# A change to a kernel

A Trainium2 kernel in Tile. Each change is traced through the code before it is run; then its result is given, and at the end why.

## The inputs

From the reference program:

~~~python
D_MODEL = 2048
BATCH = 1
SEQ = 512
DEPTH = 1
GRID_W = 64
CTX_LEN = 256
N_MIXERS = 3
N_MOD = 6
EPS = 1e-6
NEG_INF = -1e30
D_FF = 5632
FFN_CONV = 3
CHUNK = 128
A_WIDTH = 2 * D_MODEL
A_GROUPS = 16
NA_HEADS = 16
NA_HEAD_DIM = D_MODEL // NA_HEADS
NA_KH_MAX = 8
NA_KW = 16
RNN_WIDTH = D_MODEL
RNN_HEADS = 16
RNN_HEAD_DIM = RNN_WIDTH // RNN_HEADS
RNN_CONV = 4
RG_C = 8.0
N_A_LAYERS = (DEPTH + N_MIXERS - 1) // N_MIXERS
N_B_LAYERS = (DEPTH + N_MIXERS - 2) // N_MIXERS
N_C_LAYERS = (DEPTH + N_MIXERS - 3) // N_MIXERS
kernel_name = 'hybrid_interleaved_diffusion_block'
_drawn_inputs = setup_inputs
def setup_inputs(seed: int = 0) -> dict:
    key = jax.random.key(seed)
    ks = iter(jax.random.split(key, 32))
    def nrm(shape, scale):
        return jax.random.normal(next(ks), shape, jnp.float32) * scale
    D = D_MODEL
    nA, nB, nC = N_A_LAYERS, N_B_LAYERS, N_C_LAYERS
    a0 = jax.random.uniform(next(ks), (nC, 2, RNN_WIDTH), jnp.float32, 0.9, 0.999)
    s = a0 ** (1.0 / RG_C)
    c_lam = jnp.log(s) - jnp.log1p(-s)
    return {
        'x': nrm((BATCH, SEQ, D), 1.0),
        'c': nrm((BATCH, D), 1.0),
        'ctx': nrm((BATCH, CTX_LEN, D), 1.0),
        'c_ctx': nrm((D,), 1.0),
        'ada_w': nrm((DEPTH, D, N_MOD * D), D ** -0.5),
        'ada_b': nrm((DEPTH, N_MOD * D), 0.02),
        'norm_g': 1.0 + nrm((DEPTH, 2, D), 0.05),
        'ffn_w_up': nrm((DEPTH, D, 2 * D_FF), D ** -0.5),
        'ffn_conv_w': nrm((DEPTH, FFN_CONV, 2 * D_FF), FFN_CONV ** -0.5),
        'ffn_conv_b': nrm((DEPTH, 2 * D_FF), 0.02),
        'ffn_w_down': nrm((DEPTH, D_FF, D), D_FF ** -0.5),
        'a_w_in': nrm((nA, D, 2 * A_WIDTH), D ** -0.5),
        'a_g_v': 1.0 + nrm((nA, A_WIDTH), 0.05),
        'a_w_s': nrm((nA, A_GROUPS, CHUNK, CHUNK), CHUNK ** -0.5),
        'a_b_s': nrm((nA, A_GROUPS, CHUNK), 0.1),
        'a_w_out': nrm((nA, A_WIDTH, D), A_WIDTH ** -0.5),
        'b_w_qkv': nrm((nB, D, 3 * D), D ** -0.5),
        'b_rpb': nrm((nB, NA_HEADS, 2 * NA_KH_MAX - 1, 2 * NA_KW - 1), 0.2),
        'b_w_out': nrm((nB, D, D), D ** -0.5),
        'c_w_in': nrm((nC, D, 2 * RNN_WIDTH), D ** -0.5),
        'c_conv_w': nrm((nC, RNN_CONV, RNN_WIDTH), RNN_CONV ** -0.5),
        'c_conv_b': nrm((nC, RNN_WIDTH), 0.02),
        'c_w_gate': nrm((nC, 2, 2, RNN_HEADS, RNN_HEAD_DIM, RNN_HEAD_DIM), RNN_HEAD_DIM ** -0.5),
        'c_b_gate': nrm((nC, 2, 2, RNN_HEADS, RNN_HEAD_DIM), 0.1),
        'c_lam': c_lam,
        'c_w_out': nrm((nC, RNN_WIDTH, D), RNN_WIDTH ** -0.5),
        'final_g': 1.0 + nrm((D,), 0.05),
    }
def setup_inputs(seed=0):
    import zlib
    import numpy as np
    out = dict(_drawn_inputs(seed))
    spreads = {}
    factors = {'ffn_conv_b': 5.166}
    for name, (base, spread) in spreads.items():
        noise = np.random.default_rng([zlib.crc32(name.encode()), seed]).standard_normal(out[name].shape)
        drawn = base * np.exp(spread * noise) if base else spread * noise
        out[name] = jnp.asarray(drawn.astype(out[name].dtype))
    for name, factor in factors.items():
        out[name] = (out[name] * factor).astype(out[name].dtype)
    return out
~~~

## The kernel

This version passes the check below.

~~~python
from contextlib import ExitStack
import concourse.bass as bass
import concourse.tile as tile
from concourse import mybir
from concourse.masks import make_identity
F32 = mybir.dt.float32
F32R = mybir.dt.float32r
AF = mybir.ActivationFunctionType
ALU = mybir.AluOpType
P = 128
T = 512
D = 2048
ND = D // P
NT = T // P
AW = 4096
FF = 5632
NFC = FF // 512
EPS = 1e-6
LOOK = 2
HT = T // 2
PACE, HEAD, KEEP = 1.95, -1.0, 8
PIECES = ((1, 0, 1), (2, 0, 1), (3, 0, 1), (0, 0, 2), (1, 1, 2), (2, 1, 3), (3, 1, 3), (4, 1, 4),
          (5, 1, 5), (6, 1, 6), (7, 1, 8), (0, 2, 10), (1, 2, 12), (2, 3, 16), (3, 3, 16), (4, 4, 16),
          (5, 5, 16), (6, 6, 16), (7, 8, 16), (0, 10, 16), (1, 12, 16))
def build(tc, ctx, x, xT, cvec, adaT, ada_b, norm_g, w_in, g_v, w_sT, b_s, w_out,
          w_up, conv, w_down, final_g, outT):
    nc = tc.nc
    PSUM = bass.MemoryType.PSUM
    const = ctx.enter_context(tc.tile_pool(name="const", bufs=1))
    blk = ctx.enter_context(tc.tile_pool(name="blk", bufs=70))
    raw = ctx.enter_context(tc.tile_pool(name="raw", bufs=6))
    wpool = ctx.enter_context(tc.tile_pool(name="wpool", bufs=3))
    tmp = ctx.enter_context(tc.tile_pool(name="tmp", bufs=2))
    spat = ctx.enter_context(tc.tile_pool(name="spat", bufs=1))
    small = ctx.enter_context(tc.tile_pool(name="small", bufs=1))
    ps = ctx.enter_context(tc.tile_pool(name="ps", bufs=8, space=PSUM))
    def blk_t(dt=F32):
        return blk.tile([P, T], dt, tag="b", name="b")
    def tmp_t():
        return tmp.tile([P, T], F32, tag="t", name="t")
    def bank():
        return ps.tile([P, 512], F32, tag="p", name="p")
    def mm(out, lhsT, rhs, first, last):
        nc.tensor.matmul(out, lhsT, rhs, start=first, stop=last)
    def mm3(out, sh, sl, mh, ml, first, last):
        mm(out, sh, mh, first, False)
        mm(out, sh, ml, False, False)
        mm(out, sl, mh, False, last)
    def split(hi, lo, src):
        nc.scalar.activation(hi, src, AF.Copy)
        nc.vector.tensor_sub(lo, src, hi.bitcast(F32))
    ident = const.tile([P, P], F32, name="ident")
    make_identity(nc, ident)
    ones = const.tile([P, P], F32, name="ones")
    nc.vector.memset(ones, 1.0)
    eps = const.tile([P, 1], F32, name="eps")
    nc.vector.memset(eps, EPS)
    ident_r = const.tile([P, P], F32R, name="ident_r")
    nc.scalar.activation(ident_r, ident, AF.Copy)
    m = const.tile([P, 96], F32, name="m")
    m2 = const.tile([P, 2, 96], F32, name="m2")
    A = const.tile([P, 2, ND], F32, name="A")
    ssv = const.tile([P, NT, 8], F32, name="ssv")
    ssx = const.tile([P, NT, 4], F32, name="ssx")
    rv = const.tile([P, NT], F32, name="rv")
    state = {}
    def load_cb():
        c4 = blk_t()[0:4, :]
        nc.sync.dma_start(out=c4, in_=cvec.rearrange("o (j i) -> (o j) i", i=T))
        nc.scalar.activation(c4, c4, AF.Silu)
        ch, cl = blk_t(F32R)[0:4, :], blk_t(F32R)[0:4, :]
        split(ch, cl, c4)
        cb = spat.tile([P, D], F32, tag="s", name="cb")
        banks = [bank() for _ in range(4)]
        for a in range(4):
            sel = ident_r[0:4, a:a + 1].to_broadcast([4, P])
            mm(banks[a], sel, ch, True, False)
            mm(banks[a], sel, cl, False, True)
        state["cb"] = cb
        return [lambda a=a: nc.scalar.activation(cb[:, a * T:(a + 1) * T], banks[a], AF.Copy) for a in range(4)]
    def reload_cb():
        cb = spat.tile([P, D], F32, tag="s", name="cb")
        nc.sync.dma_start(out=cb, in_=cvec.to_broadcast([P, D]))
        nc.scalar.activation(cb, cb, AF.Silu)
        state["cb"] = cb
    def wload(src3, a, w):
        r = raw.tile([P, 1024], F32, tag="r", name="r")[:, :a * w]
        nc.sync.dma_start(out=r.rearrange("p (a w) -> p a w", a=a), in_=src3)
        return r
    def wsplit(src):
        w = src.shape[-1]
        h = wpool.tile([P, 1024], F32R, tag="h", name="wh")[:, :w]
        l = wpool.tile([P, 1024], F32R, tag="l", name="wl")[:, :w]
        split(h, l, src)
        return h, l
    def ada_load(j):
        return [wload(adaT[j * P:(j + 1) * P, b * 1024:(b + 1) * 1024].unsqueeze(1), 1, 1024) for b in range(2)]
    def ada_dot(j, b, r):
        nc.vector.scalar_tensor_tensor(r[b], r[b], 1.0, state["cb"][:, b * 1024:(b + 1) * 1024],
                                       op0=ALU.mult, op1=ALU.mult, accum_out=m2[:, b, j:j + 1])
    def finish_ada(js):
        nc.vector.tensor_add(m[:, js], m2[:, 0, js], m2[:, 1, js])
        nc.vector.tensor_add(m[:, js], m[:, js], bvec[:, js])
    def scale_col(i, d):
        j = (1 + 3 * i) * ND + d
        nc.vector.scalar_tensor_tensor(A[:, i, d:d + 1], m[:, j:j + 1], 1.0, ng[:, i, d:d + 1],
                                       op0=ALU.add, op1=ALU.mult)
    def rstd_cols(ss, n, w, out=None):
        def st():
            return small.tile([P, NT], F32, tag="st", name="st", bufs=6)[:, :w]
        s, v, r = st(), st(), st()
        out = r if out is None else out
        nc.scalar.activation(s, ss, AF.Sqrt, bias=eps[:, 0:1], scale=1.0 / n)
        nc.vector.tensor_scalar(v, ss, 1.0 / n, EPS, op0=ALU.mult, op1=ALU.add)
        nc.vector.reciprocal(r, s)
        nc.vector.scalar_tensor_tensor(s, r, -0.5, r, op0=ALU.mult, op1=ALU.mult)
        nc.vector.tensor_mul(s, s, v)
        nc.vector.scalar_tensor_tensor(out, s, 1.5, r, op0=ALU.add, op1=ALU.mult)
        return out
    def sum_cols(tiles, w):
        p = bank()
        for n in range(w):
            ts = slice(n * P, (n + 1) * P)
            for i, t in enumerate(tiles):
                mm(p[:, n:n + 1], t[:, ts], ones[:, 0:1], i == 0, i == len(tiles) - 1)
        return p[:, :w]
    def spread(r, w):
        p = bank()
        for n in range(w):
            mm(p[:, n * P:(n + 1) * P], r[:, n:n + 1].to_broadcast([P, P]), ident, True, True)
        return p[:, :w * P]
    def norm_out(i, src, d):
        t = tmp_t()
        j = 3 * i * ND + d
        nc.scalar.activation(t, src, AF.Identity, bias=m[:, j:j + 1], scale=A[:, i, d:d + 1])
        hi, lo = blk_t(F32R), blk_t(F32R)
        split(hi, lo, t)
        return hi, lo
    first = len(nc.cur_bb.bb.instructions)
    cb_copies = load_cb()
    bvec = const.tile([P, 96], F32, name="bvec")
    ng = const.tile([P, 2, ND], F32, name="ng")
    xt = {}
    def x_load(n):
        for q in range(4):
            xt[n, q] = blk_t()
            nc.sync.dma_start(out=xt[n, q], in_=x[n * P:(n + 1) * P, q * T:(q + 1) * T])
    x_load(0)
    ada_next = [ada_load(0), ada_load(ND)]
    nc.sync.dma_start(out=bvec, in_=ada_b)
    nc.sync.dma_start(out=ng, in_=norm_g)
    w0 = [wload(w_in[0:P, AW + c:AW + c + 1024].unsqueeze(1), 1, 1024) for c in (2048, 3072)]
    for n in range(1, NT):
        x_load(n)
    rx = [None] * NT
    nh, nl = [None] * ND, [None] * ND
    def x_squares(n, q):
        j = tmp_t()
        if n > 1 or q % 2:
            nc.vector.scalar_tensor_tensor(j, xt[n, q], 1.0, xt[n, q], op0=ALU.mult, op1=ALU.mult,
                                           accum_out=ssx[:, n, q:q + 1])
        else:
            nc.scalar.activation(j, xt[n, q], AF.Square, accum_out=ssx[:, n, q:q + 1])
    def scale_x(n, q):
        nc.vector.tensor_scalar(xt[n, q], xt[n, q], rx[n], None, op0=ALU.mult)
    def x_rstd(n):
        ssum = small.tile([P, 1], F32, tag="ss1", name="ss1")
        nc.vector.tensor_reduce(ssum, ssx[:, n, :], axis=mybir.AxisListType.X, op=ALU.add)
        r = small.tile([P, 1], F32, tag="rx", name="rx", bufs=NT)
        rx[n] = rstd_cols(ssum, D, 1, r)
        scale_x(n, 0)
    def turn(p, n, d):
        nc.tensor.transpose(p, xt[n, d // 4][:, (d % 4) * P:(d % 4 + 1) * P], ident)
    def mod_cols(d):
        finish_ada(slice(d, ND + d + 1, ND))
        scale_col(0, d)
    for q in range(4):
        x_squares(0, q)
        cb_copies[q]()
    x_rstd(0)
    nh[0], nl[0] = blk_t(F32R), blk_t(F32R)
    vb, turned = {}, {}
    def x_turn(n):
        turned[n] = bank()[:, :P]
        turn(turned[n], n, 0)
    def x_norm(n):
        ns = slice(n * P, (n + 1) * P)
        t = tmp_t()[:, :P]
        nc.scalar.activation(t, turned[n], AF.Identity, bias=m[:, 0:1], scale=A[:, 0, 0:1])
        split(nh[0][:, ns], nl[0][:, ns], t)
    x_turn(0)
    for j in (0, ND):
        for b in range(2):
            ada_dot(j, b, ada_next[j // ND])
    mod_cols(0)
    w0s = [[wpool.tile([P, 1024], F32R, tag=k, name="w" + k) for k in "hl"] for _ in range(2)]
    def w0_split(c):
        cs = slice((c % 2) * T, (c % 2 + 1) * T)
        split(w0s[c // 2][0][:, cs], w0s[c // 2][1][:, cs], w0[c // 2][:, cs])
    w0_split(0)
    x_norm(0)
    w0_split(1)
    for q in range(4):
        x_squares(1, q)
    w0_split(2)
    w0_split(3)
    fresh = []
    def x_evac():
        while fresh:
            n, cg, p = fresh.pop(0)
            vb[n, cg] = blk_t()
            nc.scalar.activation(vb[n, cg], p, AF.Copy)
    for n in range(NT):
        ns = slice(n * P, (n + 1) * P)
        more = n + 1 < NT
        if more:
            x_rstd(n + 1)
            if n + 2 < NT:
                for q in range(4):
                    x_squares(n + 2, q)
        done = []
        for c in range(4):
            if more and n and c == 2:
                x_turn(n + 1)
            h, l = w0s[c // 2]
            cs = slice((c % 2) * T, (c % 2 + 1) * T)
            p = bank()
            mm3(p, nh[0][:, ns], nl[0][:, ns], h[:, cs], l[:, cs], True, True)
            done.append((n, 4 + c, p))
        if more and not n:
            x_turn(1)
        fresh += done
        if n == 0:
            x_evac()
        if more:
            x_norm(n + 1)
            x_evac()
    def produce_steps(d):
        def load():
            ada_next[:] = [ada_load(d), ada_load(ND + d)]
        def dot(i, b):
            return lambda: ada_dot(i * ND + d, b, ada_next[i])
        def make():
            mod_cols(d)
            p = bank()
            for n in range(NT):
                turn(p[:, n * P:(n + 1) * P], n, d)
            nh[d], nl[d] = norm_out(0, p, d)
        def scales(d=d):
            for n in range(NT):
                scale_x(n, d // 4 + 1)
        steps = [dot(0, 0), dot(0, 1), dot(1, 0), dot(1, 1), make]
        if d % 4 == 2 and d < 12:
            steps.append(scales)
        return load, steps
    gv = const.tile([P, AW // P], F32, name="gv")
    cw = const.tile([P, 4, 2 * FF // P], F32, name="cw")
    fg = const.tile([P, ND], F32, name="fg")
    def late_consts():
        nc.sync.dma_start(out=gv, in_=g_v)
        nc.sync.dma_start(out=cw, in_=conv)
        nc.sync.dma_start(out=fg, in_=final_g)
    deferred = []
    def pop(k=1):
        for _ in range(k):
            if deferred:
                deferred.pop(0)()
    units = []
    def v_evac(n, cg, p, first, last):
        def f():
            if first:
                vb[n, cg] = blk_t()
                nc.scalar.activation(vb[n, cg], p, AF.Copy)
                return
            b = vb[n, cg]
            nc.vector.tensor_add(b, p, b)
            if last:
                nc.scalar.activation(b, b, AF.Gelu_apprx_tanh)
                j = tmp_t()
                nc.vector.scalar_tensor_tensor(j, b, 1.0, b, op0=ALU.mult, op1=ALU.mult,
                                               accum_out=ssv[:, n, cg:cg + 1])
        return f
    def v_prep(cg, k0, k1, kk, a):
        def f():
            return wsplit(wload(w_in[kk * P:(kk + a) * P, AW + cg * 512:AW + (cg + 1) * 512]
                                .rearrange("(a p) c -> p a c", p=P), a, 512))
        return f
    def v_comp(cg, k0, k1, kk, a):
        def f(w):
            h, l = w
            while any(nh[k] is None for k in range(kk, kk + a)):
                step()
            if kk == k0:
                state["vp"] = [bank() for _ in range(NT)]
            for n in range(NT):
                ts = slice(n * P, (n + 1) * P)
                for i in range(a):
                    k = kk + i
                    cs = slice(i * 512, (i + 1) * 512)
                    mm3(state["vp"][n], nh[k][:, ts], nl[k][:, ts], h[:, cs], l[:, cs],
                        k == k0, k == k1 - 1)
            if kk + a == k1:
                for n in range(NT):
                    deferred.append(v_evac(n, cg, state["vp"][n], k0 == 0, k1 == ND))
                pop(4)
        return f
    steps = []
    def step():
        steps.pop(0)()
    for d in range(1, ND):
        load, st = produce_steps(d)
        steps += [load] + st
    all_steps = len(steps)
    widths = []
    V0 = None
    for cg, k0, k1 in PIECES:
        if (cg, k0) == (3, 3):
            V0 = len(units)
        for kk in range(k0, k1, 2):
            a = min(2, k1 - kk)
            widths.append(a)
            units.append((v_prep(cg, k0, k1, kk, a), v_comp(cg, k0, k1, kk, a), None))
    V1 = len(units)
    def half_prep(src, k2):
        def f():
            return wsplit(wload(src(k2).rearrange("(a p) c -> p a c", p=P), 2, 512))
        return f
    yt = [None] * 32
    def rv_make():
        ss = small.tile([P, NT], F32, tag="ss", name="ss")
        nc.vector.tensor_reduce(ss, ssv, axis=mybir.AxisListType.X, op=ALU.add)
        rstd_cols(ss, AW, NT, rv)
    def sp_load(cg):
        wst = small.tile([P, 2, P], F32, tag="wst", name="wst")
        nc.sync.dma_start(out=wst, in_=w_sT[:, 2 * cg:2 * cg + 2, :])
        bst = small.tile([P, 2, P], F32, tag="bst", name="bst")
        nc.sync.dma_start(out=bst, in_=b_s[:, 2 * cg:2 * cg + 2, :].to_broadcast([P, 2, P]))
        state["wst"], state["bst"] = wst, bst
    def sp_prep(cg, c4):
        if cg == 0 and c4 == 0:
            state["sp"] = spat.tile([P, D], F32R, tag="s", name="sp")
        sp = state["sp"]
        s2, vh, vl = sp[:, :2 * P], sp[:, T:2 * T], sp[:, 2 * T:3 * T]
        if c4 % 2 == 0:
            split(s2[:, :P], s2[:, P:], state["wst"][:, c4 // 2, :])
        for n in range(NT):
            ns = slice(n * P, (n + 1) * P)
            v = vb[n, cg][:, c4 * P:(c4 + 1) * P]
            nc.scalar.activation(vh[:, ns], v, AF.Copy, scale=rv[:, n:n + 1])
            nc.vector.scalar_tensor_tensor(vl[:, ns], v, rv[:, n:n + 1], vh[:, ns].bitcast(F32),
                                           op0=ALU.mult, op1=ALU.subtract)
    def sp_comp(cg, c4):
        sp = state["sp"]
        s2, vh, vl = sp[:, :2 * P], sp[:, T:2 * T], sp[:, 2 * T:3 * T]
        gt = blk_t()
        gcol = gv[:, cg * 4 + c4:cg * 4 + c4 + 1]
        for b in range(2):
            p = bank()
            for n in (2 * b, 2 * b + 1):
                ns = slice(n * P, (n + 1) * P)
                o = p[:, (n % 2) * 2 * P:(n % 2 + 1) * 2 * P]
                mm(o, vh[:, ns], s2, True, False)
                mm(o, vl[:, ns], s2, False, True)
            p4 = p.rearrange("p (n a q) -> p n a q", n=2, a=2)
            g3 = gt[:, b * 2 * P:(b + 1) * 2 * P].rearrange("p (n q) -> p n q", n=2)
            nc.vector.scalar_tensor_tensor(
                g3, p4[:, :, 0, :], gcol, state["bst"][:, c4 // 2:c4 // 2 + 1, :].to_broadcast([P, 2, P]),
                op0=ALU.mult, op1=ALU.add)
            nc.vector.scalar_tensor_tensor(g3, p4[:, :, 1, :], gcol, g3, op0=ALU.mult, op1=ALU.add)
        state["gate", cg, c4] = gt
    def u_evac(cg, c4, p):
        def f():
            u = tmp_t()
            nc.scalar.activation(u, p, AF.Gelu_apprx_tanh)
            gt = state["gate", cg, c4]
            nc.vector.tensor_mul(gt, u, gt)
            yt[cg * 4 + c4] = gt
        return f
    def u_comp(cg, k2):
        def f(w):
            h, l = w
            if k2 == 0:
                if cg == 0:
                    pop(9)
                    rv_make()
                sp_load(cg)
                state["up"] = [bank() for _ in range(4)]
            if 3 <= k2 < 7:
                sp_comp(cg, k2 - 3)
            for c4 in range(4):
                for a in range(2):
                    k = 2 * k2 + a
                    cs = slice(a * 512 + c4 * P, a * 512 + (c4 + 1) * P)
                    mm3(state["up"][c4], h[:, cs], l[:, cs], nh[k], nl[k], k == 0, k == ND - 1)
            if k2 == ND // 2 - 1:
                for c4 in range(4):
                    deferred.append(u_evac(cg, c4, state["up"][c4]))
        return f
    for cg in range(8):
        src = lambda k2, cg=cg: w_in[k2 * 256:(k2 + 1) * 256, cg * 512:(cg + 1) * 512]
        for k2 in range(ND // 2):
            after = (lambda cg=cg, k2=k2: sp_prep(cg, k2 - 2)) if 2 <= k2 < 6 else None
            units.append((half_prep(src, k2), u_comp(cg, k2), after))
    O0 = len(units)
    ht = [None] * ND
    sacc = {}
    def sq_acc(key, d, ts=slice(0, T)):
        sq = (blk_t() if d == ND - 1 else tmp_t())[:, ts]
        nc.scalar.activation(sq, ht[d][:, ts], AF.Square)
        if key not in sacc:
            sacc[key] = blk_t()
            nc.vector.tensor_copy(sacc[key][:, ts], sq)
        elif d == ND - 1:
            sacc[key, ts.start] = sq
        else:
            nc.vector.tensor_add(sacc[key][:, ts], sacc[key][:, ts], sq)
    KH = 28
    def o_add(d, p, ts=slice(0, T)):
        nc.vector.scalar_tensor_tensor(ht[d][:, ts], p, m[:, 2 * ND + d:2 * ND + d + 1], ht[d][:, ts],
                                       op0=ALU.mult, op1=ALU.add)
    def y_split(k):
        yh, yl = blk_t(F32R), blk_t(F32R)
        split(yh, yl, yt[k])
        return yh, yl
    def o_wload(ps_, k):
        return wload(w_out[k * P:(k + 1) * P, ps_ * 1024:(ps_ + 1) * 1024].unsqueeze(1), 1, 1024)
    def o_prep(ps_, k):
        def f():
            w = o_wload(ps_, k)
            if k == 20:
                for d in range(ps_ * 8, ps_ * 8 + 8):
                    ht[d] = blk_t()
                    nc.sync.dma_start(out=ht[d], in_=xT[d * P:(d + 1) * P, :])
            return y_split(k) + wsplit(w)
        return f
    def o_comp(ps_, k):
        k1 = KH if ps_ else 32
        def f(w):
            yh, yl, h, l = w
            if k == 0:
                state["op"] = [bank() for _ in range(8)]
            for i in range(8):
                cs = slice(i * P, (i + 1) * P)
                mm3(state["op"][i], h[:, cs], l[:, cs], yh, yl, k == 0, k == k1 - 1)
            if k == k1 - 1:
                for i in range(8):
                    o_add(ps_ * 8 + i, state["op"][i])
                    if ps_ == 0:
                        deferred.append(lambda d=i: sq_acc("2", d))
        return f
    held = {}
    def o_hold(k):
        def f():
            w = o_wload(1, k)
            y = y_split(k)
            hl = []
            for c in range(2):
                h, l = blk_t(F32R), blk_t(F32R)
                split(h, l, w[:, c * T:(c + 1) * T])
                hl.append((h, l))
            held[k] = y, hl
        return f
    def half(th):
        return slice(th * HT, (th + 1) * HT)
    def oh_comp(th, i):
        def f(w):
            ts = half(th)
            p = bank()[:, ts]
            for k in range(KH, 32):
                (yh, yl), hl = held[k]
                h, l = hl[i // 4]
                cs = slice((i % 4) * P, (i % 4 + 1) * P)
                mm3(p, h[:, cs], l[:, cs], yh[:, ts], yl[:, ts], k == KH, k == 31)
            o_add(8 + i, p, ts)
            sq_acc("2", 8 + i, ts)
            if th == 1:
                if i == 1:
                    n_sum(0)
                if i == 3:
                    n_spread(0)
                pop(2)
        return f
    for k in range(32):
        units.append((o_prep(0, k), o_comp(0, k), None))
    for k in range(KH):
        units.append((o_prep(1, k), o_comp(1, k), o_hold(k + 4) if k >= KH - 4 else None))
    for th in range(2):
        for i in range(8):
            units.append((lambda: None, oh_comp(th, i), None))
    n2h, n2l = [None] * ND, [None] * ND
    nstat, n2r = {}, {}
    made = [0, 0]
    def n_sum(th):
        ts = half(th)
        nstat[th] = rstd_cols(sum_cols([sacc["2"][:, ts], sacc["2", ts.start]], 2), D, 2)
    def n_tile(th, d):
        ts = half(th)
        def f():
            if th == 0:
                scale_col(1, d)
                n2h[d], n2l[d] = blk_t(F32R), blk_t(F32R)
            t = tmp_t()[:, :HT]
            nc.vector.tensor_mul(t, n2r[th], ht[d][:, ts])
            j = 3 * ND + d
            nc.scalar.activation(t, t, AF.Identity, bias=m[:, j:j + 1], scale=A[:, 1, d:d + 1])
            split(n2h[d][:, ts], n2l[d][:, ts], t)
            made[th] += 1
        return f
    def n_spread(th):
        n2r[th] = spread(nstat[th], 2)
        for d in range(ND):
            deferred.append(n_tile(th, d))
    gated = {}
    def conv_evac(fc, i, vpart, p):
        ct = vpart * (FF // P) + fc * 4 + i
        def f():
            t = blk_t() if not vpart else tmp_t()
            nc.scalar.activation(t, p, AF.Identity, bias=cw[:, 3, ct:ct + 1], scale=cw[:, 1, ct:ct + 1])
            nc.vector.scalar_tensor_tensor(t[:, 1:], p[:, :T - 1], cw[:, 0, ct:ct + 1], t[:, 1:],
                                           op0=ALU.mult, op1=ALU.add)
            nc.vector.scalar_tensor_tensor(t[:, :T - 1], p[:, 1:], cw[:, 2, ct:ct + 1], t[:, :T - 1],
                                           op0=ALU.mult, op1=ALU.add)
            if not vpart:
                nc.scalar.activation(t, t, AF.Silu)
                state["g", fc, i] = t
            else:
                nc.vector.tensor_mul(t, t, state["g", fc, i])
                gh, gl = blk_t(F32R), blk_t(F32R)
                split(gh, gl, t)
                gated[fc, i] = (gh, gl)
        return f
    def f_comp(fc, vpart, k2):
        def f(w):
            h, l = w
            if k2 == 0:
                state["fp"] = [bank() for _ in range(4)]
            for i in range(4):
                for a in range(2):
                    k = 2 * k2 + a
                    cs = slice(a * 512 + i * P, a * 512 + (i + 1) * P)
                    mm3(state["fp"][i], h[:, cs], l[:, cs], n2h[k], n2l[k], k == 0, k == ND - 1)
            if k2 == ND // 2 - 1:
                for i in range(4):
                    deferred.append(conv_evac(fc, i, vpart, state["fp"][i]))
        return f
    def f0_comp(th, k2):
        def f(w):
            h, l = w
            ts = half(th)
            if th == 0 and k2 == 0:
                state["fp"] = [bank() for _ in range(4)]
            while made[th] < 2 * k2 + 2:
                pop()
            for i in range(4):
                for a in range(2):
                    k = 2 * k2 + a
                    cs = slice(a * 512 + i * P, a * 512 + (i + 1) * P)
                    mm3(state["fp"][i][:, ts], h[:, cs], l[:, cs], n2h[k][:, ts], n2l[k][:, ts],
                        k == 0, k == ND - 1)
            if th == 0 and k2 == 1:
                n_sum(1)
            if th == 0 and k2 == 3:
                n_spread(1)
            pop(2)
            if th == 1 and k2 == ND // 2 - 1:
                for i in range(4):
                    deferred.append(conv_evac(0, i, 0, state["fp"][i]))
        return f
    def d_evac(fc, d, p):
        def f():
            nc.vector.scalar_tensor_tensor(ht[d], p, m[:, 5 * ND + d:5 * ND + d + 1], ht[d],
                                           op0=ALU.mult, op1=ALU.add)
        return f
    def d_load(fc, q):
        dg, a = q // 2, q % 2
        r0 = fc * 512 + a * 256
        return wload(w_down[r0:r0 + 256, dg * 512:(dg + 1) * 512].rearrange("(a p) c -> p a c", p=P), 2, 512)
    def d_prep(fc, q):
        return lambda: wsplit(d_load(fc, q))
    def need_gated(fc):
        while any((fc, i) not in gated for i in range(4)):
            pop()
    def d_comp(fc, q):
        def f(w):
            h, l = w
            need_gated(fc)
            if q % 2 == 0:
                state["dp"] = [bank() for _ in range(4)]
            for i in range(4):
                for a in range(2):
                    cs = slice(a * 512 + i * P, a * 512 + (i + 1) * P)
                    k = q % 2 * 2 + a
                    mm3(state["dp"][i], h[:, cs], l[:, cs], *gated[fc, k], k == 0, k == 3)
                if q % 2:
                    deferred.append(d_evac(fc, q // 2 * 4 + i, state["dp"][i]))
            pop(1)
        return f
    last_w = {}
    def e_prep(q):
        def f():
            w = d_load(NFC - 1, q)
            for a in range(2):
                h, l = blk_t(F32R), blk_t(F32R)
                split(h, l, w[:, a * 512:(a + 1) * 512])
                last_w[q // 2, q % 2 * 2 + a] = (h, l)
        return f
    def e_evac(th, d, p):
        ts = half(th)
        def f():
            nc.vector.scalar_tensor_tensor(ht[d][:, ts], p[:, :HT], m[:, 5 * ND + d:5 * ND + d + 1],
                                           ht[d][:, ts], op0=ALU.mult, op1=ALU.add)
            sq_acc("3", d, ts) if th == 0 or d else sq_first(ts)
            nc.scalar.activation(ht[d][:, ts], ht[d][:, ts], AF.Copy, scale=fg[:, d:d + 1])
        return f
    def sq_first(ts):
        sq = tmp_t()[:, ts]
        nc.scalar.activation(sq, ht[0][:, ts], AF.Square)
        nc.vector.tensor_copy(sacc["3"][:, ts], sq)
    def fin_stats(th):
        ts = half(th)
        state["fin", th] = rstd_cols(sum_cols([sacc["3"][:, ts], sacc["3", ts.start]], 2), D, 2)
    def fin_out(th):
        ts = half(th)
        r = spread(state["fin", th], 2)
        rs = blk_t()[:, :HT]
        nc.scalar.activation(rs, r, AF.Copy)
        for g in range(4):
            o = raw.tile([P, 4, HT], F32, tag="r", name="r")
            for a in range(4):
                h = ht[4 * g + a][:, ts]
                if a == 3:
                    nc.gpsimd.tensor_mul(o[:, a, :], h, rs)
                else:
                    nc.vector.tensor_mul(o[:, a, :], h, r)
            nc.sync.dma_start(out=outT[g * 512:(g + 1) * 512, ts].rearrange("(a p) t -> p a t", p=P), in_=o)
    def e_comp(th, q):
        def f(w):
            need_gated(NFC - 1)
            ts = half(th)
            for d in (2 * q, 2 * q + 1):
                p = bank()
                for a in range(4):
                    h, l = last_w[d // 4, a]
                    cs = slice((d % 4) * P, (d % 4 + 1) * P)
                    gh, gl = gated[NFC - 1, a]
                    mm3(p[:, :HT], h[:, cs], l[:, cs], gh[:, ts], gl[:, ts], a == 0, a == 3)
                deferred.append(e_evac(th, d, p))
            pop(2)
            if th == 1 and q == 2:
                fin_stats(0)
            if th == 1 and q == 4:
                fin_out(0)
        return f
    def up_units(fc):
        for vpart in range(2):
            c0 = vpart * FF + fc * 512
            src = lambda k2, c0=c0: w_up[k2 * 256:(k2 + 1) * 256, c0:c0 + 512]
            if fc == 0 and vpart == 0:
                for th in range(2):
                    for k2 in range(ND // 2):
                        units.append((half_prep(src, k2), f0_comp(th, k2), None))
                continue
            for k2 in range(ND // 2):
                units.append((half_prep(src, k2), f_comp(fc, vpart, k2), None))
    up_units(0)
    for fc in range(1, NFC):
        up_units(fc)
        for q in range(8):
            last = fc == NFC - 1
            units.append((d_prep(fc - 1, q), d_comp(fc - 1, q), e_prep(q) if last else None))
    for th in range(2):
        for q in range(8):
            units.append((lambda: None, e_comp(th, q), None))
    def ride(i):
        for lo, hi, j0, cnt in ((V0, V1, 2, 1), (O0, O0 + 54, 3, 3)):
            if lo <= i < hi:
                cnt *= ND
                for j in range((i - lo) * cnt // (hi - lo), (i + 1 - lo) * cnt // (hi - lo)):
                    j += j0 * ND
                    r = ada_load(j)
                    ada_dot(j, 0, r)
                    ada_dot(j, 1, r)
                    if (j + 1) % ND == 0:
                        finish_ada(slice(j + 1 - ND, j + 1))
    ready = {i: units[i][0]() for i in range(LOOK)}
    for _ in range(5):
        step()
    x_evac()
    ktiles = 0
    def keep_order(start, stop):
        prev = {}
        for k, ins in enumerate(nc.cur_bb.bb.instructions[start:], start):
            if ins.engine in prev:
                tc.add_manual_dep(ins, prev[ins.engine].name, mybir.DependencyInfo(
                    mybir.DependencyClass.NoSync, mybir.DependencyReason.DATA), reason="order of the start")
            if k < stop:
                prev[ins.engine] = ins
    for i, (_, comp, after) in enumerate(units):
        if i == KEEP:
            keep = len(nc.cur_bb.bb.instructions)
        if i == KEEP + 20:
            keep_order(first, keep)
        if i == 14:
            late_consts()
        if i == O0:
            reload_cb()
        comp(ready.pop(i))
        pop(1)
        if after:
            after()
        ride(i)
        if steps:
            ktiles += widths[i]
            while steps and all_steps - len(steps) < PACE * (ktiles - HEAD):
                step()
        if i + LOOK < len(units):
            ready[i + LOOK] = units[i + LOOK][0]()
    while deferred:
        pop()
    fin_stats(1)
    fin_out(1)
def kernel(**inputs):
    import numpy as np
    import concourse.bacc as bacc
    from concourse.bass_utils import run_bass_kernel_spmd as run
    def cols(a):
        a = np.asarray(a)
        return np.ascontiguousarray(np.moveaxis(a.reshape(a.shape[:-1] + (-1, P)), -1, 0))
    i = {k: np.asarray(v) for k, v in inputs.items()}
    ins = {
        "x": i["x"][0],
        "xT": i["x"][0].T,
        "c": i["c"],
        "adaT": i["ada_w"][0].T,
        "ada_b": cols(i["ada_b"][0]),
        "norm_g": cols(i["norm_g"][0]),
        "w_in": i["a_w_in"][0],
        "g_v": cols(i["a_g_v"][0]),
        "w_sT": np.transpose(i["a_w_s"][0], (2, 0, 1)),
        "b_s": i["a_b_s"],
        "w_out": i["a_w_out"][0],
        "w_up": i["ffn_w_up"][0],
        "conv": np.concatenate([cols(i["ffn_conv_w"][0]), cols(i["ffn_conv_b"])], axis=1),
        "w_down": i["ffn_w_down"][0],
        "final_g": cols(i["final_g"]),
    }
    nc = bacc.Bacc("TRN2", target_bir_lowering=False, num_devices=1)
    arrays, args = {}, []
    for name, a in ins.items():
        a = np.ascontiguousarray(a)
        arrays[f"in_{name}"] = a
        args.append(nc.dram_tensor(f"in_{name}", a.shape, mybir.dt.from_np(a.dtype), kind="ExternalInput").ap())
    args.append(nc.dram_tensor("out_T", (D, T), F32, kind="ExternalOutput").ap())
    with tile.TileContext(nc) as tc, ExitStack() as ctx:
        build(tc, ctx, *args)
    r = run(nc, [arrays], core_ids=[0])
    return np.ascontiguousarray(r.results[0]["out_T"].T)[None]
~~~

## The check

Each version is built for the chip and then run in the instruction-level simulator with its race detector on. The run must end, and the outputs must be finite and agree with the reference within bounds. A version can fail by a data race, a semaphore race, a deadlock, NaN or inf, wrong values, a read of memory that it has not written, or a refusal by the build. The simulator fills memory that was never written with NaN and refuses most reads of bytes that still belong to an earlier tile. Tile gives a tile its slot at its first write; tiles of one tag take their slots in the order in which the code first writes them, while other ready work may be reordered; a deadlock over slots is found when the kernel is built.

## Change 1, to the kernel above

~~~diff
--- before.py
+++ after.py
@@ -18,10 +18,10 @@
 EPS = 1e-6
 LOOK = 2
 HT = T // 2
-PACE, HEAD, KEEP = 1.95, -1.0, 8
+PACE, HEAD, KEEP = 1.7, -1.0, 8
 PIECES = ((1, 0, 1), (2, 0, 1), (3, 0, 1), (0, 0, 2), (1, 1, 2), (2, 1, 3), (3, 1, 3), (4, 1, 4),
-          (5, 1, 5), (6, 1, 6), (7, 1, 8), (0, 2, 10), (1, 2, 12), (2, 3, 16), (3, 3, 16), (4, 4, 16),
-          (5, 5, 16), (6, 6, 16), (7, 8, 16), (0, 10, 16), (1, 12, 16))
+          (5, 1, 5), (6, 1, 6), (7, 1, 7), (0, 2, 9), (1, 2, 11), (2, 3, 13), (3, 3, 16), (4, 4, 16),
+          (5, 5, 16), (6, 6, 16), (7, 7, 16), (0, 9, 16), (1, 11, 16), (2, 13, 16))
 def build(tc, ctx, x, xT, cvec, adaT, ada_b, norm_g, w_in, g_v, w_sT, b_s, w_out,
           w_up, conv, w_down, final_g, outT):
     nc = tc.nc
@@ -155,8 +155,8 @@
     rx = [None] * NT
     nh, nl = [None] * ND, [None] * ND
     def x_squares(n, q):
-        j = tmp_t()
-        if n > 1 or q % 2:
+        j = blk_t()
+        if q % 2:
             nc.vector.scalar_tensor_tensor(j, xt[n, q], 1.0, xt[n, q], op0=ALU.mult, op1=ALU.mult,
                                            accum_out=ssx[:, n, q:q + 1])
         else:
@@ -185,7 +185,7 @@
         turn(turned[n], n, 0)
     def x_norm(n):
         ns = slice(n * P, (n + 1) * P)
-        t = tmp_t()[:, :P]
+        t = blk_t()[:, :P]
         nc.scalar.activation(t, turned[n], AF.Identity, bias=m[:, 0:1], scale=A[:, 0, 0:1])
         split(nh[0][:, ns], nl[0][:, ns], t)
     x_turn(0)
@@ -210,11 +210,20 @@
             n, cg, p = fresh.pop(0)
             vb[n, cg] = blk_t()
             nc.scalar.activation(vb[n, cg], p, AF.Copy)
+    def v_prep(cg, k0, k1, kk, a):
+        def f():
+            return wsplit(wload(w_in[kk * P:(kk + a) * P, AW + cg * 512:AW + (cg + 1) * 512]
+                                .rearrange("(a p) c -> p a c", p=P), a, 512))
+        return f
+    ready = {}
     for n in range(NT):
         ns = slice(n * P, (n + 1) * P)
         more = n + 1 < NT
         if more:
             x_rstd(n + 1)
+            if n == 2:
+                for i in range(LOOK):
+                    ready[i] = v_prep(*PIECES[i], 0, 1)()
             if n + 2 < NT:
                 for q in range(4):
                     x_squares(n + 2, q)
@@ -248,7 +257,8 @@
             nh[d], nl[d] = norm_out(0, p, d)
         def scales(d=d):
             for n in range(NT):
-                scale_x(n, d // 4 + 1)
+                t = xt[n, d // 4 + 1]
+                nc.scalar.activation(t, t, AF.Copy, scale=rx[n])
         steps = [dot(0, 0), dot(0, 1), dot(1, 0), dot(1, 1), make]
         if d % 4 == 2 and d < 12:
             steps.append(scales)
@@ -279,11 +289,6 @@
                 j = tmp_t()
                 nc.vector.scalar_tensor_tensor(j, b, 1.0, b, op0=ALU.mult, op1=ALU.mult,
                                                accum_out=ssv[:, n, cg:cg + 1])
-        return f
-    def v_prep(cg, k0, k1, kk, a):
-        def f():
-            return wsplit(wload(w_in[kk * P:(kk + a) * P, AW + cg * 512:AW + (cg + 1) * 512]
-                                .rearrange("(a p) c -> p a c", p=P), a, 512))
         return f
     def v_comp(cg, k0, k1, kk, a):
         def f(w):
@@ -682,7 +687,6 @@
                     ada_dot(j, 1, r)
                     if (j + 1) % ND == 0:
                         finish_ada(slice(j + 1 - ND, j + 1))
-    ready = {i: units[i][0]() for i in range(LOOK)}
     for _ in range(5):
         step()
     x_evac()
~~~

### Trace

Step 1. The hunks in order.
- `PACE` 1.95 to 1.7; `PIECES` re-cut for cg 7, 0, 1 and 2, with one piece more.
- `x_squares`: scratch `j` from tag "t" (2 slots) to tag "b" (70 slots); the engine is now chosen by `q % 2` alone.
- `x_norm`: scratch `t` moves to tag "b".
- `v_prep` is defined earlier; `ready` is filled inside the `n` loop at `n == 2`, touching tags "r", "h" and "l".
- `scales`: VectorE `tensor_scalar` becomes a ScalarE Copy with `scale=rx[n]`, in place on `xt`.
- The old `v_prep` and the old `ready = {...}` line are removed.

Step 2. Do the new pieces still cover k 0..16 once per cg? cg 0: 0-2, 2-9, 9-16. cg 1: 0-1, 1-2, 2-11, 11-16. cg 2: 0-1, 1-3, 3-13, 13-16. cg 3: 0-1, 1-3, 3-16. cg 4: 1-4, 4-16. cg 5: 1-5, 5-16. cg 6: 1-6, 6-16. cg 7: 1-7, 7-16. For cg 4..7 the k=0 part comes from the `w0s` loop as `done.append((n, 4 + c, p))`. Each cg has one piece that starts at 0 (or the `w0s` part) and one that ends at 16, so `first` and `last` in `v_evac` each fire once. `(3, 3)` still exists, so `V0` is set; `V1 - V0` changes, but `ride` divides `cnt * ND` columns by integer arithmetic over whatever span, so all 16 columns of group 2 are done. Coverage holds.

Step 3. Does the slower `PACE` leave an `nh[k]` unmade? `v_comp` runs `while any(nh[k] is None ...): step()`, which forces production. The guard answers it for any pace.

Step 4. Is the early `ready` the right data? `PIECES[0]` is (1, 0, 1), so the call is `v_prep(1, 0, 1, 0, 1)`: kk=0, a=1. Unit 0 was built with kk=0 and a=min(2,1)=1. `PIECES[1]` is (2, 0, 1), the same shape for unit 1. Keys 0 and 1 are popped by `comp(ready.pop(i))`, and unit 2 is prepared at i=0. The weights match.

Step 5. `x_squares` scratch in "b". `accum_out=ssx[:, n, q:q+1]` is unchanged, and both engines write it in the old form. Live "b" tiles at this stage: 3 for the c rows, 16 for `xt`, 2 for nh/nl[0], then a few scratch tiles and the `vb` tiles, at most 16. That stays well below 70 at the start. Every scratch tile dies at its own write or at the following `split`. The scratch does not run short here.

Step 6. `scales` on ScalarE: `scale=rx[n]` is a [P, 1] fp32 tile in SBUF, of tag "rx" with `bufs=NT`, so all four stay live. The Trainium skill's ScalarE page allows scale as a `[128,1]` per-partition pointer operand. `xt` is written in place, element onto itself. The reader is `turn`, later in code, and Tile tracks that dependency. Legal.

Step 7. Slots for the moved `ready`. Tag "h" of `wpool` has `bufs=3`, and so has "l". Which tiles hold them when `n == 2` is reached? `w0s` makes two tiles of each tag, first written by `w0_split(0)` and `w0_split(2)`. That is slots 1 and 2. `ready[0]` calls `wsplit`, which takes slot 3 of "h" and of "l". `ready[1]` calls `wsplit` again: a fourth tile of each. It must receive the slot of `w0s[0]` or `w0s[1]`, or of `ready[0]`.

Step 8. When do those three slots come free? `w0s[0]` is read by `mm3(p, nh[0][:, ns], nl[0][:, ns], h[:, cs], l[:, cs], True, True)` for c=0,1 at every n, including n=3. `w0s[1]` is read for c=2,3, also at n=3. `ready[0]` is read by unit 0, after the whole loop. A tile is released only after all its accessors, so the earliest release is after matmuls of trip n=3.

Step 9. Is that only a delay? The matmuls at n=3 read `nh[0][:, 384:512]` and `nl[0][:, 384:512]`. These are written by `x_norm(3)`, called at the end of trip n=2 under `if more: x_norm(n + 1)`. Its first instruction is `nc.scalar.activation(t, turned[n], ...)`, and its `split` is a ScalarE Copy followed by a VectorE subtract. In code order all of it comes after the `ready` block at the top of trip n=2. If the scheduler may move `x_norm(3)` ahead of the stalled `split` of `ready[1]`, all is well, since the slot queue of tag "h" does not bind tag "b".

Step 10. May it move ahead? `keep_order(first, keep)` runs at i = 28. It walks the instructions from `first`, taken before `load_cb()`, and for each adds `tc.add_manual_dep(ins, prev[ins.engine].name, ...)`, with `prev` advancing while `k < stop`. `keep` is taken at i == 8, long after the `n` loop. So every instruction of the start is chained to the preceding one of its own engine in code order. The ScalarE chain includes the `split` of `ready[1]` (`nc.scalar.activation(hi, src, AF.Copy)`) and, behind it, `x_norm(3)`.

Step 11. The chain of waits by hand:
- the ScalarE write of `ready[1]`'s "h" tile needs a slot, hence a release of `w0s[0]` at the earliest;
- that release needs the c=0,1 matmuls of n=3;
- those need `nh[0][:, 384:512]` from `x_norm(3)`;
- `x_norm(3)` on ScalarE is ordered after the write of `ready[1]`.
This is a closed cycle. In the earlier code the `ready` line came after the loop, so `x_norm(3)` preceded both splits in the ScalarE chain and no cycle arose.

Step 12. Could something open it? `if n == 2` sits inside `if more`, with 3 < 4, so it runs. No other tile of tag "h" is released earlier, because the tag has had only these three tiles. Trip n=1's matmuls do not free `w0s`, since trips 2 and 3 still read it. The raw loads are not the obstacle: the `ada_dot` calls before the loop free four of the six "r" slots. VectorE repeats the same cycle through the "l" tile and the `tensor_sub` of `x_norm(3)`.

Step 13. Weighing. Pieces, pace, scratch tiles and the ScalarE `scales` all close. The early `ready` needs a fourth slot of a three-slot tag while both `w0s` tiles still have readers whose inputs sit behind it in the enforced engine order. The cycle does not depend on timing, and it is met while the build allocates slots, before any simulated instruction. The forecast is a deadlock over slots.

Verdict before the run: it deadlocks (chance of passing: 5 in 100).

### Result

The version deadlocked.

~~~text
DeadlockException: Deadlock detected!
Tile wst_3460 (needed by I-3461, InstDMACopy from kernel.py::340) is waiting for a slot of tag 'wst' (without tag= or offset=, a tile's tag is its name) of pool 'small' (bufs=1); all of that tag's slots are held by wst_3112.
Tile bst_3462 (needed by I-3463, InstDMACopy from kernel.py::342) is waiting for a slot of tag 'bst' (without tag= or offset=, a tile's tag is its name) of pool 'small' (bufs=1); all of that tag's slots are held by bst_3114.
Tile sp_3204 (needed by I-3205, InstActivation from kernel.py::50) is waiting for a slot of tag 's' of pool 'spat' (bufs=1); all of that tag's slots are held by cb_103.
Tile wh_347 (needed by I-349, InstActivation from kernel.py::50) is waiting for a slot of tag 'h' of pool 'wpool' (bufs=3); all of that tag's slots are held by wh_200, wh_202, wh_341.
Tile r_488 (needed by I-489, InstDMACopy from kernel.py::88) is waiting for a slot of tag 'r' (without tag= or offset=, a tile's tag is its name) of pool 'raw' (bufs=6); all of that tag's slots are held by r_345, r_400, r_402, r_404, r_406, r_444.
If the tiles on a line above must be live at the same time, raise bufs= for their tag or give some of them another tag.
  line 758, in kernel: with tile.TileContext(nc) as tc, ExitStack() as ctx:
~~~

## Trying a fix

Steps 7 to 11 found this fault: wh_347 is the "h" tile of `ready[1]`, I-349 its ScalarE write, wh_200 and wh_202 are `w0s`, wh_341 is `ready[0]`. A repair must put that second split behind `x_norm(3)`; only the first fits early.

~~~diff
--- before.py
+++ after.py
@@ -223,5 +223,5 @@
             x_rstd(n + 1)
             if n == 2:
-                for i in range(LOOK):
+                for i in range(LOOK - 1):
                     ready[i] = v_prep(*PIECES[i], 0, 1)()
             if n + 2 < NT:
@@ -688,4 +688,5 @@
                     if (j + 1) % ND == 0:
                         finish_ada(slice(j + 1 - ND, j + 1))
+    ready[LOOK - 1] = units[LOOK - 1][0]()
     for _ in range(5):
         step()
~~~

`ready[0]` takes the free third slot at `n == 2`. `ready[1]` now follows `x_norm(3)` and the n=3 matmuls in code, so its wait for `w0s[0]` can end. Tag "b" is the remaining risk: 32 `vb` tiles, at most 32 `nh`/`nl` tiles and the shrinking `xt` peak near 68 of 70, with the moved scratch dead by then. Both weight keys still exist for units 0 and 1. A pass is likely. Chance of passing: 88 in 100.

The patched version passed the check.

The run confirms that the patch cures the fault: with only `ready[0]` early, the build finishes and the check, which runs in the simulator, passes. "must put that second split behind `x_norm(3)`" is too strong: a free slot would also do, for instance with `w0s` in tiles of another tag. In code the patch moves the load of `ready[1]` behind the loop too; "r" could have let that load stay in the loop.

## Why change 1 failed

The rule: a prefetch needs a free slot whenever the work that would free one depends on instructions held behind it on its own engine. The fault comes from `bufs=3` for "h" and "l" together with the code order that `keep_order` enforces at the start. Before the change `ready` followed the loop, so `x_norm(3)` stood ahead of both splits. The patch restores that order for the second split alone.

On a chip. The build stops while the instructions are being ordered, so no program exists and nothing reaches a chip.

The trace in hindsight. Steps 7, 8, 10 and 11 decided it, and they hold: three "h" slots, a fourth tile at n=2, readers of `w0s` up to n=3, and the enforced order. Step 9's question, whether `x_norm(3)` could slip ahead, is settled by the stop: it did not. That `keep_order` held it rests on the code, since the message prints no such edge. Step 12's same cycle on "l" is not in the message. The patched version passes with the new pieces, the pace, the "b" scratch and the ScalarE `scales` in place, as steps 2 to 6 expected. Step 2 errs in one detail: for cg 4 to 7 no piece starts at 0, so `first` in `v_evac` never fires there, and `x_evac` writes their `vb` tiles; the coverage still holds.

To carry over. When a prefetch is moved earlier, count the tiles of its tag that still have a reader to come, the prefetched ones included, against `bufs`. If a slot is freed only by later work, check whether an enforced engine order puts that work's inputs behind the prefetch.
